# A change to a kernel

A Trainium2 kernel in raw Bass. Each change is traced through the code before it is run; then its result is given, and at the end why.

## The inputs

From the reference program:

~~~python
D_MODEL = 1024
BATCH = 1
SEQ = 256
DEPTH = 2
N_A_LAYERS = DEPTH // 2
N_B_LAYERS = DEPTH - N_A_LAYERS
N_DENSE = (DEPTH + 1) // 2
N_MOE = DEPTH // 2
D_RNN = D_MODEL
N_LRU_BLOCKS = 8
LRU_BW = D_RNN // N_LRU_BLOCKS
CONV_W = 4
LRU_C = 8.0
N_HEADS = 16
HEAD_DIM = 64
D_ATTN = N_HEADS * HEAD_DIM
Q_BLOCK = 128
D_FF = 2816
N_EXPERTS = 8
TOP_K = 2
D_EXP = 3584
EPS = 1e-6
kernel_name = "yoco_rglru_fox_moe_hybrid"
_drawn_inputs = setup_inputs
def setup_inputs(seed: int = 0) -> dict:
    key = jax.random.key(seed)
    ks = jax.random.split(key, 24)
    f32 = jnp.float32
    def nrm(k, shape, fan_in):
        return jax.random.normal(k, shape, f32) * (fan_in ** -0.5)
    x = jax.random.normal(ks[0], (BATCH, SEQ, D_MODEL), f32)
    norm_g = 1.0 + 0.02 * jax.random.normal(ks[1], (DEPTH, 2, D_MODEL), f32)
    lru_w_in = nrm(ks[2], (N_A_LAYERS, D_MODEL, 2 * D_RNN), D_MODEL)
    lru_conv_w = nrm(ks[3], (N_A_LAYERS, CONV_W, D_RNN), CONV_W)
    lru_conv_b = 0.02 * jax.random.normal(ks[4], (N_A_LAYERS, D_RNN), f32)
    lru_gate_w = nrm(ks[5], (N_A_LAYERS, 2, N_LRU_BLOCKS, LRU_BW, LRU_BW), LRU_BW)
    lru_gate_b = 0.1 * jax.random.normal(ks[6], (N_A_LAYERS, 2, D_RNN), f32)
    u = jax.random.uniform(ks[7], (N_A_LAYERS, D_RNN), f32, minval=0.9, maxval=0.999)
    s = u ** (1.0 / LRU_C)
    lru_lambda = jnp.log(s) - jnp.log1p(-s)
    lru_w_out = nrm(ks[8], (N_A_LAYERS, D_RNN, D_MODEL), D_RNN)
    kv_norm_g = 1.0 + 0.02 * jax.random.normal(ks[9], (D_MODEL,), f32)
    w_kvf = nrm(ks[10], (D_MODEL, 2 * D_ATTN + N_HEADS), D_MODEL)
    b_f = 3.0 + 0.5 * jax.random.normal(ks[11], (N_HEADS,), f32)
    fox_w_qg = nrm(ks[12], (N_B_LAYERS, D_MODEL, 2 * D_ATTN), D_MODEL)
    fox_w_o = nrm(ks[13], (N_B_LAYERS, D_ATTN, D_MODEL), D_ATTN)
    mlp_w_gu = nrm(ks[14], (N_DENSE, D_MODEL, 2 * D_FF), D_MODEL)
    mlp_w_down = nrm(ks[15], (N_DENSE, D_FF, D_MODEL), D_FF)
    moe_router = nrm(ks[16], (N_MOE, D_MODEL, N_EXPERTS), D_MODEL)
    moe_w_gu = nrm(ks[17], (N_MOE, N_EXPERTS, D_MODEL, 2 * D_EXP), D_MODEL)
    moe_w_down = nrm(ks[18], (N_MOE, N_EXPERTS, D_EXP, D_MODEL), D_EXP)
    final_norm_g = 1.0 + 0.02 * jax.random.normal(ks[19], (D_MODEL,), f32)
    return {"x": x, "norm_g": norm_g, "lru_w_in": lru_w_in, "lru_conv_w": lru_conv_w,
            "lru_conv_b": lru_conv_b, "lru_gate_w": lru_gate_w, "lru_gate_b": lru_gate_b,
            "lru_lambda": lru_lambda, "lru_w_out": lru_w_out, "kv_norm_g": kv_norm_g,
            "w_kvf": w_kvf, "b_f": b_f, "fox_w_qg": fox_w_qg, "fox_w_o": fox_w_o,
            "mlp_w_gu": mlp_w_gu, "mlp_w_down": mlp_w_down, "moe_router": moe_router,
            "moe_w_gu": moe_w_gu, "moe_w_down": moe_w_down, "final_norm_g": final_norm_g}
def setup_inputs(seed=0):
    import zlib
    import numpy as np
    out = dict(_drawn_inputs(seed))
    spreads = {}
    factors = {'kv_norm_g': 3.728, 'final_norm_g': 2.83}
    for name, (base, spread) in spreads.items():
        noise = np.random.default_rng([zlib.crc32(name.encode()), seed]).standard_normal(out[name].shape)
        drawn = base * np.exp(spread * noise) if base else spread * noise
        out[name] = __import__('jax').numpy.asarray(drawn.astype(out[name].dtype))
    for name, factor in factors.items():
        out[name] = (out[name] * factor).astype(out[name].dtype)
    return out
~~~

## The kernel

This version passes the check below. Parts that the changes do not touch are left out, as marked.

~~~python
from contextlib import ExitStack
import concourse.bass as bass
from concourse import mybir
P = 128
D = 1024
T = 256
NT = T // P
KD = D // P
NHEADS = 16
HD = D // NHEADS
D_FF = 2816
D_EXP = 3584
NE = 8
EPS = 1e-6
# ... lines 15 to 17 left out
UW = 2048
RAW = 6
SPL = 3
LEAD = SPL - 1
HALF = D // 2
PS = 4
NPH = NHEADS // 2
# ... lines 25 to 32 stand in the diff
NPAIR = 4
WIDE = 1024
# ... lines 35 to 45 left out
R_NORM, R_KVN, R_CB, R_CW, R_GB, R_LAM, R_END = 0, 32, 40, 48, 80, 96, 104
def yoco_kernel(nc, x_in, norm_g, lru_w_in, lru_conv_w, lru_conv_b, lru_gate_w, lru_gate_b, lru_lambda,
                lru_w_out, kv_norm_g, w_kvf, b_f, fox_w_qg, fox_w_o, mlp_w_gu, mlp_w_down,
                moe_router, moe_w_gu, moe_w_down, final_norm_g, out):
    f32, f32r, bf16, i32 = mybir.dt.float32, mybir.dt.float32r, mybir.dt.bfloat16, mybir.dt.int32
    ALU, ACT, AX = mybir.AluOpType, mybir.ActivationFunctionType, mybir.AxisListType
    ctx = ExitStack()
    with ctx:
        def sb(name, shape, dt=f32, into=ctx):
            return into.enter_context(nc.sbuf_tensor(name, shape, dt))
        def sem(name):
            return ctx.enter_context(nc.semaphore(name))
        raw = sb("raw", [P, RAW, UW])
        w_hi = sb("w_hi", [P, SPL, UW], f32r)
        w_lo = sb("w_lo", [P, SPL, UW], f32r)
        act_hi = sb("act_hi", [P, KD, T], f32r)
        act_lo = sb("act_lo", [P, KD, T], f32r)
        alt_hi = sb("alt_hi", [P, KD, T], f32r)
        alt_lo = sb("alt_lo", [P, KD, T], f32r)
        x = sb("x", [P, NT, D])
        xs = sb("xs", [P, NT, D])
        ident = sb("ident", [P, P])
        ones = sb("ones", [P, T])
        upto = sb("upto", [P, P])
        before = sb("before", [P, P])
# ... lines 71 to 73 left out
        cols = sb("cols", [P, R_END])
# ... lines 75 to 79 left out
        bf_col = sb("bf_col", [NHEADS, 1])
        head_1 = sb("head_1", [P, NHEADS])
        ss = sb("ss", [P, 4, NT])
        msq = sb("msq", [P, 4, NT])
        rstd = sb("rstd", [P, 4, NT])
        neghalf = sb("neghalf", [P, NT])
# ... lines 86 to 120 left out
            k_T = sb("k_T", [P, KD, T], f32, att)
            q_T = sb("q_T", [P, KD, T], f32, att)
            v_sb = sb("v_sb", [P, NT, D], f32, att)
            f_s = sb("f_s", [NHEADS, 8, T], f32, att)
            c_neg = sb("c_neg", [P, T], f32r, att)
            c_sel = sb("c_sel", [P, NPH, P], f32r, att)
# ... lines 127 to 131 left out
            hid_hi = sb("hid_hi", [P, 2, 512], f32r, ffn)
            hid_lo = sb("hid_lo", [P, 2, 512], f32r, ffn)
            silu = sb("silu", [P, WIDE], f32, ffn)
            hid = sb("hid", [P, WIDE], f32, ffn)
# ... lines 136 to 143 left out
        banks2 = [ctx.enter_context(nc.psum_tensor(f"bank{2 * i}_{2 * i + 1}", [P, WIDE], f32)) for i in range(4)]
# ... lines 145 to 149 left out
        bank = [banks2[i // 2][:, (i % 2) * 512:(i % 2 + 1) * 512] for i in range(8)]
# ... lines 151 to 153 left out
        hi_done, lo_done, unit_used = sem("hi_done"), sem("lo_done"), sem("unit_used")
        x0_loaded, x1_loaded, rows_loaded, bf_loaded, gatew_loaded = (sem(n) for n in ("x0_loaded", "x1_loaded", "rows_loaded", "bf_loaded", "gatew_loaded"))
        first_hi, first_lo, rstd0_ready, msq0_ready = sem("first_hi"), sem("first_lo"), sem("rstd0_ready"), sem("msq0_ready")
        smallw_loaded, gfin_loaded, stored = (sem(n) for n in ("smallw_loaded", "gfin_loaded", "stored"))
        blank, consts = sem("blank"), sem("consts")
        rows_T, cols_ready = sem("rows_T"), sem("cols_ready")
# ... lines 160 to 165 stand in the diff
        sig_done, loga_ready, decay_done, bx_done, sqrt_done, gelu_done = (sem(n) for n in ("sig_done", "loga_ready", "decay_done", "bx_done", "sqrt_done", "gelu_done"))
        yl_ready, alt_hi_done, alt_lo_done, x_added = (sem(n) for n in ("yl_ready", "alt_hi_done", "alt_lo_done", "x_added"))
        silu_done, h_done, hid_hi_done, hid_lo_done = (sem(n) for n in ("silu_done", "h_done", "hid_hi_done", "hid_lo_done"))
        f_done, f_abs, f_exp, c_blank, c_ready, c_hi_done, c_lo_done, c_sel_ready = (sem(n) for n in ("f_done", "f_abs", "f_exp", "c_blank", "c_ready", "c_hi_done", "c_lo_done", "c_sel_ready"))
        k_ready, v_ready, q_ready, tg_ready = (sem(n) for n in ("k_ready", "v_ready", "q_ready", "tg_ready"))
# ... lines 171 to 183 left out
        def square(w, col_half, k_half):
            return w.rearrange("(k p) n -> p k n", p=P)[:, 4 * k_half:4 * k_half + 4, HALF * col_half:HALF * col_half + HALF]
        w_in, w_out, w_gu, w_dn = lru_w_in[0], lru_w_out[0], mlp_w_gu[0], mlp_w_down[0]
        w_qg, w_o = fox_w_qg[0], fox_w_o[0]
        dn_v = w_dn.rearrange("(k p) n -> p k n", p=P)
# ... lines 189 to 201 left out
        def _(sp):
            def load(u, n, width, src):
                if not (isinstance(n, int) and u + RAW * n < RAW):
                    sp.wait_ge(lo_done, units(u, n) - RAW + 1)
                dst = raw[:, u % RAW, :].rearrange("p (k n) -> p k n", n=width)
                sp.dma_start(dst, src).then_inc(raw_full[u % RAW], 16)
# ... lines 208 to 217 left out
            with sp.Fori(0, (PAIRS - 1) // 2) as i:
                for m in range(2):
                    u = U_FF + 2 + 3 * m
# ... lines 221 to 231 stand in the diff
                load(U_O + c, 0, HALF, square(w_o, c % 2, c // 2))
# ... lines 233 to 258 left out
        def _(pool):
# ... lines 260 to 271 left out
            g.affine_select(out=before[:], in_=ones[:, 0:P], compare_op=ALU.is_ge, fill=0.0, base=-1,
# ... lines 273 to 284 stand in the diff
                g.tensor_scalar(msq[:, 0, t:t + 1], ss[:, 0, t:t + 1], 1.0 / D, EPS, ALU.mult, ALU.add).then_inc(msq0_ready, 1)
                pool.wait_ge(msq0_ready, t + 1)
                g.tensor_tensor(rstd[:, 0, t:t + 1], msq[:, 0, t:t + 1], neghalf[:, 0:1], ALU.pow).then_inc(ready, 1)
# ... lines 288 to 298 stand in the diff
            pool.dma_start(gmoe_bc[:], norm_g[1, 1].partition_broadcast(P)).then_inc(gmoe_loaded, 16)
# ... lines 300 to 321 left out
            g.tensor_tensor(zeros[:, 0:2], neghalf[:], neghalf[:], ALU.add).then_inc(y_most_stored, 1)
            pool.wait_ge(y_most_stored, 1)
            for t in range(NT):
# ... lines 325 to 331 stand in the diff
            def split_hi(u, n=0):
                act.wait_ge(raw_full[u % RAW], raw_count(u, n))
                if not (isinstance(n, int) and u + RAW * n < SPL):
                    act.wait_ge(unit_used, units(u, n) - SPL + 1)
# ... lines 336 to 350 stand in the diff
                             (R_CW, lru_conv_w[0].rearrange("w (c p) -> (w c) p", p=P)),
# ... lines 352 to 355 left out
            squares(0)
            act.wait_ge(raw_full[0], raw_count(0, 0))
# ... lines 358 to 364 stand in the diff
            def last_tap(u):
                act.wait_ge(unit_used, u + 1)
# ... lines 367 to 427 left out
            a.activation(wf_hi[:], wf_raw[:], ACT.Copy).then_inc(small_hi, 1)
# ... lines 429 to 488 stand in the diff
                    act.wait_ge(pv_done, i)
                a.activation(prob_T[:], banks2[1][:].rearrange("p (e n) -> p e n", e=2)[:, :, 0:3 * P], ACT.Copy).then_inc(pt_ready, 1)
# ... lines 491 to 611 left out
        def _(dve):
            v = nc.vector
            chain = [0]
            def link(ins):
                chain[0] += 1
                ins.then_inc(link_v, 1)
                dve.wait_ge(link_v, chain[0])
            def split_lo(u, n=0):
                dve.wait_ge(hi_done, units(u, n) + 1)
                v.tensor_tensor(w_lo[:, u % SPL, :], raw[:, u % RAW, :], w_hi[:, u % SPL, :].bitcast(f32),
                                ALU.subtract).then_inc(lo_done, 1)
# ... lines 623 to 639 stand in the diff
                link(v.tensor_tensor(s(3), s(2), s(4), ALU.mult))
                link(v.tensor_tensor(s(4), s(3), s(3), ALU.mult))
            def log1p_series(s, powers):
                for n in powers:
                    if n == 15:
                        link(v.tensor_scalar(s(5), s(4), 1.0 / n, None, ALU.mult))
                    else:
                        link(v.scalar_tensor_tensor(out=s(5), in0=s(5), scalar=1.0 / n, in1=s(4), op0=ALU.add, op1=ALU.mult))
            def log_sigmoid(s, z_min, out_scale, out):
# ... lines 649 to 659 stand in the diff
            link(v.tensor_copy(cols[:], bank[7][:, 0:R_END]))
            lam = cols[:, R_LAM:R_LAM + KD]
# ... lines 662 to 665 left out
            for t, ready in enumerate((rstd0_ready, rstd_ready)):
                dve.wait_ge(ready, 1)
# ... lines 668 to 677 stand in the diff
                part = slice(2 * c, 2 * c + 2)
                dve.wait_ge(gelu_done, c + 1)
                v.tensor_tensor(gelu[:, part, :], gelu[:, part, :], rc[:, part, :], ALU.mult).then_inc(yl_ready, 1)
            def gated_lo(c):
                part = slice(2 * c, 2 * c + 2)
# ... lines 683 to 756 left out
            v.tensor_tensor(wf_lo[:], wf_raw[:], wf_hi[:].bitcast(f32), ALU.subtract).then_inc(small_lo, 1)
            router_gain = cols[:, R_NORM + 3 * KD:R_NORM + 4 * KD].rearrange("p (c o) -> p c o", o=1)
            v.tensor_tensor(rt_g[:], rt_raw[:], router_gain.to_broadcast([P, KD, NE]), ALU.mult).then_inc(small_lo, 1)
# ... lines 760 to 831 stand in the diff
                    dve.wait_ge(pt_done, i - 1)
# ... lines 833 to 838 left out
            def norms(i):
# ... lines 840 to 842 left out
                for e in range(2):
# ... lines 844 to 852 stand in the diff
                                       op0=ALU.mult, op1=ALU.add, accum_out=ms3[:, 1, t:t + 1]).then_inc(sq3_dve, 1)
# ... lines 854 to 1029 left out
            for half in range(2):
                for t in range(NT):
                    w = slice(HALF * half, HALF * half + HALF)
                    dve.wait_ge(scattered, 2 * half + t + 1)
                    last = v.scalar_tensor_tensor(out=x[:, t, w], in0=bank[2 * t + half], scalar=gate_l[:, t:t + 1], in1=x[:, t, w],
                                                  op0=ALU.mult, op1=ALU.add)
                    if half:
# ... lines 1037 to 1043 stand in the diff
                                       op0=ALU.mult, op1=ALU.mult).then_inc(out_ready, 1)
        @block.tensor
        def _(pe):
            t_ = nc.tensor
            def mm3(dst, l_hi, l_lo, r_hi, r_lo, start, stop):
                t_.matmul(dst, l_lo, r_hi, start=start, stop=False)
                t_.matmul(dst, l_hi, r_lo, start=False, stop=False)
                return t_.matmul(dst, l_hi, r_hi, start=False, stop=stop)
            def unit_ready(u, n=0):
                pe.wait_ge(lo_done, units(u, n) + 1)
            def stationary_unit(u, n, a_hi, a_lo, dst, first_count=None, between=None):
                if u == 0:
                    pe.wait_ge(first_lo, 1)
                else:
                    unit_ready(u, n)
                for f in range(2):
                    if f and between:
                        between()
                    for k in range(KD):
                        if first_count is not None and f == 0:
                            pe.wait_ge(act_lo_done, first_count + k + 1)
                            if u == 0 and k == KD // 2:
                                unit_ready(u)
                        w = slice(k * 256 + f * P, k * 256 + f * P + P)
                        last = mm3(dst[:, f * T:(f + 1) * T], w_hi[:, u % SPL, w], w_lo[:, u % SPL, w],
                                   a_hi[:, k, :], a_lo[:, k, :], k == 0, k == KD - 1)
                last.then_inc(unit_used, 1)
            def moving_unit(u, a_hi, a_lo, k_half, dst, before_k=None):
                unit_ready(u)
                for k in range(4):
                    kk = 4 * k_half + k
                    if before_k:
                        before_k(kk)
                    for t in range(NT):
                        w = slice(k * 512, k * 512 + 512)
                        last = mm3(dst[t][:], a_hi[:, kk, t * P:(t + 1) * P], a_lo[:, kk, t * P:(t + 1) * P],
                                   w_hi[:, u % SPL, w], w_lo[:, u % SPL, w], kk == 0, kk == KD - 1)
                last.then_inc(unit_used, 1)
            def moving_unit_by_t(u, a_hi, a_lo, k_half, dst, half_done, before_k=None, between=None):
                unit_ready(u)
                for t in range(NT):
                    if t and between:
                        between()
                    for k in range(4):
                        kk = 4 * k_half + k
                        if before_k and t == 0:
                            before_k(kk)
                        w = slice(k * 512, k * 512 + 512)
# ... lines 1092 to 1114 stand in the diff
                if c == 0:
                    pe.wait_ge(gatew_loaded, 16)
# ... lines 1117 to 1126 left out
            for u in range(8):
                if u >= 4:
                    pe.wait_ge(xc_ready, 2 * (u - 4) + 2)
# ... lines 1130 to 1144 stand in the diff
                pe.wait_ge(hid_lo_done, p + 1)
                for k in range(2):
                    for t in range(NT):
                        h = slice(k * T + t * P, k * T + (t + 1) * P)
                        for half in range(2):
                            w = slice(k * D + half * HALF, k * D + half * HALF + HALF)
# ... lines 1151 to 1159 stand in the diff
                    u = U_FF + 3 * m - 1
                    pe.wait_ge(h_done, 2 * i + m - 1)
                    ff_gate_up(u, i, m)
                    ff_down(u + 2, i, 2 * i + m - 1, m - 1, False, False)
# ... lines 1164 to 1186 stand in the diff
            pe.wait_ge(v_ready, 4)
# ... lines 1188 to 1406 left out
~~~

## The check

Each version is built for the chip and then run in the instruction-level simulator with its race detector on. The run must end, and the outputs must be finite and agree with the reference within bounds. A version can fail by a data race, a semaphore race, a deadlock, NaN or inf, wrong values, a read of memory that it has not written, or a refusal by the build. The simulator fills memory that was never written with NaN and refuses most reads of bytes that still belong to an earlier tile.

## Change 1, to the kernel above

~~~diff
--- before.py
+++ after.py
@@ -25,8 +25,8 @@
 U_XB, U_GB, U_OUT = 0, 4, 8
 PAIRS = D_FF // (2 * P)
 U_FF = 12
-U_K = U_FF + 3 * PAIRS
-U_V, U_Q, U_G, U_O = U_K + 4, U_K + 8, U_K + 12, U_K + 16
+U_V = U_FF + 3 * PAIRS
+U_K, U_Q, U_G, U_O = U_V + 4, U_V + 8, U_V + 12, U_V + 16
 U_MOE = U_O + 4
 JU = 42
 J6 = JU // RAW
@@ -160,6 +160,7 @@
         small_hi, small_lo = sem("small_hi"), sem("small_lo")
         lam_abs, lam_exp = sem("lam_abs"), sem("lam_exp")
         sq_act, sq_dve, msq_ready, rstd_ready, xs_ready = (sem(n) for n in ("sq_act", "sq_dve", "msq_ready", "rstd_ready", "xs_ready"))
+        ms_ready, rms_ready, xs_act_ready, w_part, d_part, hT_done = (sem(n) for n in ("ms_ready", "rms_ready", "xs_act_ready", "w_part", "d_part", "hT_done"))
         norm_T, act_hi_done, act_lo_done = sem("norm_T"), sem("act_hi_done"), sem("act_lo_done")
         link_v = sem("link_v")
         tap_ready, xc_ready, gates_done, half_ready = (sem(n) for n in ("tap_ready", "xc_ready", "gates_done", "half_ready"))
@@ -221,11 +222,11 @@
                     load(u, i, 256, cols256(w_gu, 2 * i + 1 + m))
                     load(u + 1, i, 256, cols256(w_gu, 2 * i + 1 + m + PAIRS))
                     load(u + 2, i, D, dn_v[:, bass.ds(4 * i + 2 * m, 2), :])
-            load(U_K - 1, 0, D, dn_v[:, 2 * PAIRS - 2:2 * PAIRS, :])
+            load(U_V - 1, 0, D, dn_v[:, 2 * PAIRS - 2:2 * PAIRS, :])
+            for c in range(4):
+                load(U_V + c, 0, HALF, square(w_kvf[:, D:2 * D], c // 2, c % 2))
             for c in range(4):
                 load(U_K + c, 0, 256, cols256(w_kvf, c))
-            for c in range(4):
-                load(U_V + c, 0, HALF, square(w_kvf[:, D:2 * D], c // 2, c % 2))
             for c in range(8):
                 load(U_Q + c, 0, 256, cols256(w_qg, c))
             for c in range(4):
@@ -273,12 +274,10 @@
                             pattern=[[1, P]], channel_multiplier=-1).then_inc(consts, 1)
             g.affine_select(out=mask2[:, P:2 * P], in_=mask2[:, P:2 * P], compare_op=ALU.is_ge, fill=NEG, base=0,
                             pattern=[[-1, P]], channel_multiplier=1).then_inc(consts, 1)
-            def norm_scale(n):
-                pool.wait_ge(sq_act, n + 1)
-                pool.wait_ge(sq_dve, n + 1)
-                g.tensor_scalar(msq[:, n, :], ss[:, n, :], 1.0 / D, EPS, ALU.mult, ALU.add).then_inc(msq_ready, 1)
-                pool.wait_ge(msq_ready, n)
-                g.tensor_tensor(rstd[:, n, :], msq[:, n, :], neghalf[:], ALU.pow).then_inc(rstd_ready, 1)
+            def inverse_rms(n):
+                for t in range(NT):
+                    pool.wait_ge(ms_ready, 2 * (n - 1) + t + 1)
+                    g.tensor_tensor(rstd[:, n, t:t + 1], msq[:, n, t:t + 1], neghalf[:, 0:1], ALU.pow).then_inc(rms_ready, 1)
             g.memset(zeros[:], 0.0).then_inc(zeros_ready, 1)
             for t, (squared, ready) in enumerate(((sq_act, rstd0_ready), (sq_dve, rstd_ready))):
                 pool.wait_ge(squared, 1)
@@ -288,11 +287,13 @@
             pool.dma_start(wf_raw[:], w_kvf.rearrange("(k p) n -> p k n", p=P)[:, :, 2 * D:]).then_inc(smallw_loaded, 16)
             pool.dma_start(rt_raw[:], moe_router[0].rearrange("(k p) n -> p k n", p=P)).then_inc(smallw_loaded, 16)
             pool.dma_start(bf_col[:], b_f.rearrange("(h o) -> h o", o=1)).then_inc(bf_loaded, 16)
-            norm_scale(1)
+            inverse_rms(1)
             pool.wait_ge(zeros_ready, 1)
+            pool.wait_ge(unit_used, U_FF + 5)
             for b in range(ROWS // P):
                 pool.dma_start(tok_rows[b * P:(b + 1) * P, :], zeros[:]).then_inc(tok_blank, 16)
-            norm_scale(2)
+            inverse_rms(2)
+            pool.wait_ge(unit_used, U_K + 1)
             for b in range(ROWS // P):
                 pool.dma_start(y_rows[b * P:(b + 1) * P, :], zeros[:]).then_inc(y_blank, 16)
             pool.wait_ge(s_done, NPH)
@@ -325,7 +326,11 @@
                 for c, into in enumerate((xs, xs_g)):
                     g.indirect_dma_start(out=into[:, t, :], out_offset=None, in_=y_rows[:, :],
                                          in_offset=bass.IndirectOffsetOnAxis(ap=row_i[:, c, t:t + 1], axis=0)).then_inc(y_back[t][c], 16)
-            norm_scale(3)
+            pool.wait_ge(sq_act, 2)
+            pool.wait_ge(sq_dve, 2)
+            g.tensor_scalar(msq[:, 3, :], ss[:, 3, :], 1.0 / D, EPS, ALU.mult, ALU.add).then_inc(msq_ready, 1)
+            pool.wait_ge(msq_ready, 1)
+            g.tensor_tensor(rstd[:, 3, :], msq[:, 3, :], neghalf[:], ALU.pow).then_inc(rstd_ready, 1)
         @block.scalar
         def _(act):
             a = nc.scalar
@@ -336,15 +341,22 @@
                 a.activation(w_hi[:, u % SPL, :], raw[:, u % RAW, :], ACT.Copy).then_inc(hi_done, 1)
             def squares(n):
                 a.activation(xs[:, 0, :], x[:, 0, :], ACT.Square, accum_out=ss[:, n, 0:1]).then_inc(sq_act, 1)
-            def norm_hi(m, gain, hi, lo_before=None):
+            def norm_hi(gain, hi):
                 for c in range(KD):
-                    if lo_before is not None:
-                        if c % 2 == 0:
-                            act.wait_ge(act_lo_done, lo_before + c + 2)
-                    elif c % 2 == 0:
-                        act.wait_ge(norm_T, 4 * m + c // 2 + 1)
+                    if c % 2 == 0:
+                        act.wait_ge(norm_T, c // 2 + 1)
                     a.activation(hi[:, c, :], bank[c // 2][:, (c % 2) * T:(c % 2 + 1) * T], ACT.Copy,
                                  scale=cols[:, gain + c:gain + c + 1]).then_inc(act_hi_done, 1)
+            def block_hi(n, t, gain, hi):
+                for c in range(KD):
+                    if c % 2 == 0:
+                        act.wait_ge(norm_T, 4 + 8 * (n - 1) + 4 * t + c // 2 + 1)
+                    lo = (c % 2) * T + t * P
+                    a.activation(hi[:, c, t * P:(t + 1) * P], bank[4 + c // 2][:, lo:lo + P], ACT.Copy,
+                                 scale=cols[:, gain + c:gain + c + 1]).then_inc(act_hi_done, 1)
+            def scale_half(n):
+                act.wait_ge(rms_ready, 2 * n)
+                a.activation(xs[:, 1, HALF:], x[:, 1, HALF:], ACT.Copy, scale=rstd[:, n, 1:2]).then_inc(xs_act_ready, 1)
             for row, src in ((R_NORM, norm_g.rearrange("l s (c p) -> (l s c) p", p=P)),
                              (R_KVN, kv_norm_g.rearrange("(c p) -> c p", p=P)),
                              (R_CB, lru_conv_b[0].rearrange("(c p) -> c p", p=P)),
@@ -358,7 +370,7 @@
             a.activation(w_hi[:, 0, 0:UW // 2], raw[:, 0, 0:UW // 2], ACT.Copy).then_inc(first_hi, 1)
             a.activation(w_hi[:, 0, UW // 2:], raw[:, 0, UW // 2:], ACT.Copy).then_inc(hi_done, 1)
             act.wait_ge(cols_ready, 1)
-            norm_hi(0, R_NORM, act_hi)
+            norm_hi(R_NORM, act_hi)
             split_hi(1)
             act.wait_ge(lam_abs, 1)
             a.activation(lam_s[:, 1, :], lam_s[:, 0, :], ACT.Exp, scale=-1.0).then_inc(lam_exp, 1)
@@ -429,60 +441,66 @@
             split_hi(11)
             split_hi(12)
             split_hi(13)
-            act.wait_ge(x_added, 3)
-            squares(1)
-            norm_hi(1, R_NORM + KD, act_hi)
+            block_hi(1, 0, R_NORM + KD, act_hi)
+            scale_half(1)
+            block_hi(1, 1, R_NORM + KD, act_hi)
             split_hi(U_FF + LEAD)
             def ff_silu(u_gate, n, p, m):
                 act.wait_ge(unit_used, units(u_gate, n) + 1)
-                if not (isinstance(p, int) and p == 0):
-                    act.wait_ge(h_done, p)
+                act.wait_ge(h_done, p)
                 a.activation(silu[:, 0:512], bank[4 + 2 * (m % 2)][:], ACT.Silu).then_inc(silu_done, 1)
             def ff_hid(p, m):
                 act.wait_ge(h_done, p + 1)
                 a.activation(hid_hi[:, m % 2, :], hid[:, 0:512], ACT.Copy).then_inc(hid_hi_done, 1)
-            ff_silu(U_FF, 0, 0, 0)
+            act.wait_ge(unit_used, U_FF + 1)
+            a.activation(silu[:, 0:512].rearrange("p (t n) -> p t n", t=NT),
+                         banks2[0][:].rearrange("p (t n) -> p t n", t=NT)[:, :, 0:256], ACT.Silu).then_inc(silu_done, 1)
             split_hi(U_FF + 1 + LEAD)
-            ff_hid(0, 0)
-            split_hi(U_FF + 2 + LEAD)
+            act.wait_ge(hT_done, 1)
+            a.activation(hid_hi[:, 0, :], bank[4][:], ACT.Copy).then_inc(hid_hi_done, 1)
             with act.Fori(0, (PAIRS - 1) // 2) as i:
                 for m in (1, 2):
                     u = U_FF + 3 * m - 1
                     p = 2 * i + m
+                    split_hi(u + LEAD, i)
                     ff_silu(u, i, p, m)
                     split_hi(u + 1 + LEAD, i)
                     act.wait_ge(unit_used, units(u, i))
                     ff_hid(p, m)
                     split_hi(u + 2 + LEAD, i)
-                    split_hi(u + 3 + LEAD, i)
-            act.wait_ge(x_added, 6)
-            squares(2)
-            norm_hi(2, R_KVN, alt_hi)
-            norm_hi(2, R_NORM + 2 * KD, act_hi, 2 * KD)
-            act.wait_ge(f_abs, 1)
-            a.activation(f_s[:, 2, :], f_s[:, 1, :], ACT.Exp, scale=-1.0).then_inc(f_exp, 1)
-            split_hi(U_K + LEAD)
+            split_hi(U_V + 1)
+            block_hi(2, 0, R_KVN, alt_hi)
+            split_hi(U_V + 2)
+            scale_half(2)
+            block_hi(2, 1, R_KVN, alt_hi)
             for k in range(1, 13):
-                if k == 6:
+                if k == 2:
+                    for c in range(KD):
+                        a.activation(act_hi[:, c, :], bank[4 + c // 2][:, (c % 2) * T:(c % 2 + 1) * T], ACT.Copy,
+                                     scale=cols[:, R_NORM + 2 * KD + c:R_NORM + 2 * KD + c + 1]).then_inc(act_hi_done, 1)
+                if k == 5:
+                    act.wait_ge(f_abs, 1)
+                    a.activation(f_s[:, 2, :], f_s[:, 1, :], ACT.Exp, scale=-1.0).then_inc(f_exp, 1)
+                if k == 9:
                     act.wait_ge(c_ready, 1)
                     act.wait_ge(c_blank, 1)
                     for row in (0, 64):
                         a.activation(c_neg[row:row + NHEADS, :], f_s[:, 0, :], ACT.Copy, scale=-1.0).then_inc(c_hi_done, 1)
-                if 1 <= k <= 4:
-                    act.wait_ge(unit_used, U_K + k)
-                    a.activation(k_T[:, 2 * k - 2:2 * k, :], bank[4 + (k - 1) % 2][:].rearrange("p (c n) -> p c n", c=2),
-                                 ACT.Copy).then_inc(k_ready, 1)
-                if k in (6, 8):
-                    half = (k - 6) // 2
-                    act.wait_ge(unit_used, U_K + k)
+                if k in (2, 4):
+                    half = (k - 2) // 2
+                    act.wait_ge(unit_used, U_V + k)
                     for t in range(NT):
                         a.activation(v_sb[:, t, HALF * half:HALF * half + HALF], bank[2 * half + t][:], ACT.Copy).then_inc(v_ready, 1)
+                if 5 <= k <= 8:
+                    act.wait_ge(unit_used, U_V + k)
+                    a.activation(k_T[:, 2 * (k - 5):2 * (k - 5) + 2, :], bank[4 + (k - 5) % 2][:].rearrange("p (c n) -> p c n", c=2),
+                                 ACT.Copy).then_inc(k_ready, 1)
                 if 9 <= k <= 12:
-                    act.wait_ge(unit_used, U_K + k)
+                    act.wait_ge(unit_used, U_V + k)
                     a.activation(q_T[:, 2 * (k - 9):2 * (k - 9) + 2, :], bank[4 + (k - 9) % 2][:].rearrange("p (c n) -> p c n", c=2),
                                  ACT.Copy, scale=HD ** -0.5).then_inc(q_ready, 1)
                 if k < 12:
-                    split_hi(U_K + k + LEAD)
+                    split_hi(U_V + k + LEAD)
             def probs_T(i):
                 act.wait_ge(pt_done, i + 1)
                 if i:
@@ -623,17 +641,45 @@
             def squares(n):
                 v.tensor_tensor_reduce(out=xs[:, 1, :], in0=x[:, 1, :], in1=x[:, 1, :], scale=1.0, scalar=0.0,
                                        op0=ALU.mult, op1=ALU.add, accum_out=ss[:, n, 1:2]).then_inc(sq_dve, 1)
-            def scale_x(n):
-                dve.wait_ge(rstd_ready, n + 1)
-                for t in range(NT):
-                    v.tensor_scalar(xs[:, t, :], x[:, t, :], rstd[:, n, t:t + 1], None, ALU.mult).then_inc(xs_ready, 1)
-            def norm_lo(i, gain, hi, lo, chunks=range(KD)):
+            def norm_lo(before, gain, hi, lo, first_bank=0, chunks=range(KD)):
                 for c in chunks:
                     if c % 2 == 0:
-                        dve.wait_ge(act_hi_done, KD * i + c + 2)
-                    v.scalar_tensor_tensor(out=lo[:, c, :], in0=bank[c // 2][:, (c % 2) * T:(c % 2 + 1) * T],
+                        dve.wait_ge(act_hi_done, before + c + 2)
+                    v.scalar_tensor_tensor(out=lo[:, c, :], in0=bank[first_bank + c // 2][:, (c % 2) * T:(c % 2 + 1) * T],
                                            scalar=cols[:, gain + c:gain + c + 1], in1=hi[:, c, :].bitcast(f32),
                                            op0=ALU.mult, op1=ALU.subtract).then_inc(act_lo_done, 1)
+            def block_lo(n, t, gain, hi, lo, chunks=range(KD)):
+                for c in chunks:
+                    if c % 2 == 0:
+                        dve.wait_ge(act_hi_done, KD + 16 * (n - 1) + 8 * t + c + 2)
+                    at = (c % 2) * T + t * P
+                    v.scalar_tensor_tensor(out=lo[:, c, t * P:(t + 1) * P], in0=bank[4 + c // 2][:, at:at + P],
+                                           scalar=cols[:, gain + c:gain + c + 1], in1=hi[:, c, t * P:(t + 1) * P].bitcast(f32),
+                                           op0=ALU.mult, op1=ALU.subtract).then_inc(act_lo_done, 1)
+            def mean_square(n, t, part, so_far, into, count_sem=None):
+                ins = v.tensor_tensor_reduce(out=xs[:, t, part], in0=x[:, t, part], in1=x[:, t, part], scale=1.0 / D, scalar=so_far,
+                                             op0=ALU.mult, op1=ALU.add, accum_out=into)
+                if count_sem is None:
+                    link(ins)
+                else:
+                    ins.then_inc(count_sem, 1)
+            def block0_norm(n):
+                dve.wait_ge(x_added, 4 * (n - 1) + 2)
+                mean_square(n, 0, slice(0, D), EPS, msq[:, n, 0:1], ms_ready)
+                dve.wait_ge(rms_ready, 2 * n - 1)
+                v.tensor_scalar(xs[:, 0, :], x[:, 0, :], rstd[:, n, 0:1], None, ALU.mult).then_inc(xs_ready, 1)
+            def block1_first_half(n):
+                dve.wait_ge(x_added, 4 * (n - 1) + 3)
+                mean_square(n, 1, slice(0, HALF), EPS, ss[:, n, 1:2])
+            def block1_second_half(n):
+                dve.wait_ge(x_added, 4 * (n - 1) + 4)
+                mean_square(n, 1, slice(HALF, D), ss[:, n, 1:2], msq[:, n, 1:2], ms_ready)
+            def block1_scale(n):
+                dve.wait_ge(rms_ready, 2 * n)
+                v.tensor_scalar(xs[:, 1, 0:HALF], x[:, 1, 0:HALF], rstd[:, n, 1:2], None, ALU.mult).then_inc(xs_ready, 1)
+            def add_half(t, half):
+                w = slice(HALF * half, HALF * half + HALF)
+                v.tensor_tensor(x[:, t, w], x[:, t, w], bank[2 * half + t][:], ALU.add).then_inc(x_added, 1)
             def log1p_ratio(s):
                 link(v.tensor_scalar(s(3), s(2), 2.0, None, ALU.add))
                 link(v.reciprocal(s(4), s(3)))
@@ -649,11 +695,6 @@
                 link(v.scalar_tensor_tensor(out=s(5), in0=s(5), scalar=1.0, in1=s(3), op0=ALU.add, op1=ALU.mult))
                 link(v.scalar_tensor_tensor(out=s(5), in0=s(5), scalar=-2.0, in1=z_min, op0=ALU.mult, op1=ALU.add))
                 link(v.tensor_scalar(out, s(5), out_scale, None, ALU.mult))
-            def add_to_x(count_sem, banks, halves=(0, 1)):
-                for t in range(NT):
-                    for half in halves:
-                        part = x[:, t, HALF * half:HALF * half + HALF]
-                        v.tensor_tensor(part, part, banks(t, half), ALU.add).then_inc(count_sem, 1)
             dve.wait_ge(x1_loaded, 16)
             squares(0)
             dve.wait_ge(rows_T, 1)
@@ -668,10 +709,10 @@
                 v.tensor_scalar(xs[:, t, :], x[:, t, :], rstd[:, 0, t:t + 1], None, ALU.mult).then_inc(xs_ready, 1)
             dve.wait_ge(first_hi, 1)
             v.tensor_tensor(w_lo[:, 0, 0:UW // 2], raw[:, 0, 0:UW // 2], w_hi[:, 0, 0:UW // 2].bitcast(f32), ALU.subtract).then_inc(first_lo, 1)
-            norm_lo(0, R_NORM, act_hi, act_lo, range(KD // 2))
+            norm_lo(0, R_NORM, act_hi, act_lo, 0, range(KD // 2))
             dve.wait_ge(hi_done, 1)
             v.tensor_tensor(w_lo[:, 0, UW // 2:], raw[:, 0, UW // 2:], w_hi[:, 0, UW // 2:].bitcast(f32), ALU.subtract).then_inc(lo_done, 1)
-            norm_lo(0, R_NORM, act_hi, act_lo, range(KD // 2, KD))
+            norm_lo(0, R_NORM, act_hi, act_lo, 0, range(KD // 2, KD))
             split_lo(1)
             split_lo(2)
             def gated(c):
@@ -760,72 +801,94 @@
             v.memset(top2[:], 3e38)
             split_lo(11)
             split_lo(12)
+            dve.wait_ge(w_part, 1)
+            add_half(0, 0)
+            dve.wait_ge(w_part, 2)
+            add_half(0, 1)
+            block0_norm(1)
             dve.wait_ge(unit_used, U_OUT + 3)
-            add_to_x(x_added, lambda t, half: bank[2 * half + t][:], (0,))
-            split_lo(13)
+            add_half(1, 0)
+            block1_first_half(1)
+            block_lo(1, 0, R_NORM + KD, act_hi, act_lo, range(0, 4))
             dve.wait_ge(unit_used, U_OUT + 4)
-            add_to_x(x_added, lambda t, half: bank[2 * half + t][:], (1,))
-            dve.wait_ge(x_added, 4)
-            squares(1)
-            scale_x(1)
-            norm_lo(1, R_NORM + KD, act_hi, act_lo)
+            add_half(1, 1)
+            block1_second_half(1)
+            block_lo(1, 0, R_NORM + KD, act_hi, act_lo, range(4, 8))
+            block1_scale(1)
+            block_lo(1, 1, R_NORM + KD, act_hi, act_lo)
+            split_lo(U_FF + 1)
             split_lo(U_FF + LEAD)
-            split_lo(U_FF + 1 + LEAD)
             def ff_hid(u_up, n, p, m):
                 dve.wait_ge(silu_done, p + 1)
                 dve.wait_ge(unit_used, units(u_up, n) + 1)
-                if not (isinstance(p, int) and p == 0):
-                    dve.wait_ge(hid_lo_done, p)
+                dve.wait_ge(hid_lo_done, p)
                 v.tensor_tensor(hid[:, 0:512], silu[:, 0:512], bank[5 + 2 * (m % 2)][:], ALU.mult).then_inc(h_done, 1)
                 dve.wait_ge(hid_hi_done, p + 1)
                 v.tensor_tensor(hid_lo[:, m % 2, :], hid[:, 0:512], hid_hi[:, m % 2, :].bitcast(f32), ALU.subtract).then_inc(hid_lo_done, 1)
-            ff_hid(U_FF + 1, 0, 0, 0)
-            split_lo(U_FF + 2 + LEAD)
+            dve.wait_ge(silu_done, 1)
+            dve.wait_ge(unit_used, U_FF + 2)
+            v.tensor_tensor(hid[:, 0:512].rearrange("p (t n) -> p t n", t=NT), silu[:, 0:512].rearrange("p (t n) -> p t n", t=NT),
+                            banks2[1][:].rearrange("p (t n) -> p t n", t=NT)[:, :, 0:256], ALU.mult).then_inc(h_done, 1)
+            split_lo(U_FF + 1 + LEAD)
+            dve.wait_ge(hid_hi_done, 1)
+            v.tensor_tensor(hid_lo[:, 0, :], bank[4][:], hid_hi[:, 0, :].bitcast(f32), ALU.subtract).then_inc(hid_lo_done, 1)
             with dve.Fori(0, (PAIRS - 1) // 2) as i:
                 for m in (1, 2):
                     u = U_FF + 3 * m - 1
+                    split_lo(u + LEAD, i)
                     split_lo(u + 1 + LEAD, i)
                     ff_hid(u + 1, i, 2 * i + m, m)
                     split_lo(u + 2 + LEAD, i)
-                    split_lo(u + 3 + LEAD, i)
-            dve.wait_ge(unit_used, U_K)
-            add_to_x(x_added, lambda t, half: bank[2 * half + t][:])
-            dve.wait_ge(x_added, 8)
-            squares(2)
-            scale_x(2)
-            norm_lo(2, R_KVN, alt_hi, alt_lo)
-            norm_lo(3, R_NORM + 2 * KD, act_hi, act_lo)
-            v.memset(c_neg[:].bitcast(i32), 0).then_inc(c_blank, 1)
-            dve.wait_ge(f_done, 1)
-            dve.wait_ge(bf_loaded, 16)
-            link(v.tensor_scalar(f_s[:, 0, :], bank[6][0:NHEADS, 0:T], bf_col[:, 0:1], None, ALU.add))
-            v.scalar_tensor_tensor(out=f_s[:, 1, :], in0=f_s[:, 0, :], scalar=-1.0, in1=f_s[:, 0, :], op0=ALU.mult,
-                                   op1=ALU.max).then_inc(f_abs, 1)
-            link(v.tensor_scalar(f_s[:, 6, :], f_s[:, 0, :], 0.0, None, ALU.min))
-            split_lo(U_K + LEAD)
+            dve.wait_ge(d_part, 1)
+            add_half(0, 0)
+            add_half(0, 1)
+            block0_norm(2)
+            dve.wait_ge(d_part, 2)
+            add_half(1, 0)
+            block1_first_half(2)
+            block_lo(2, 0, R_KVN, alt_hi, alt_lo, range(0, 2))
+            dve.wait_ge(unit_used, U_V)
+            add_half(1, 1)
+            block_lo(2, 0, R_KVN, alt_hi, alt_lo, range(2, 4))
+            split_lo(U_V + 1)
+            block1_second_half(2)
+            block_lo(2, 0, R_KVN, alt_hi, alt_lo, range(4, 8))
+            block1_scale(2)
+            split_lo(U_V + 2)
+            block_lo(2, 1, R_KVN, alt_hi, alt_lo)
             f_step = lambda n: f_s[:, n, :]
             for k in range(1, 12):
-                if k == 1:
+                if k == 2:
+                    norm_lo(5 * KD, R_NORM + 2 * KD, act_hi, act_lo, 4)
+                    v.memset(c_neg[:].bitcast(i32), 0).then_inc(c_blank, 1)
+                if k in (3, 4):
+                    e = k - 3
+                    part = slice(64 * e, 64 * e + 64)
+                    of_pair = head_1[part, :].rearrange("p (i e) -> p i e", e=2)[:, :, e:e + 1]
+                    v.tensor_copy(c_sel[part, :, :], of_pair.to_broadcast([64, NPH, P])).then_inc(c_sel_ready, 1)
+                if k == 5:
+                    dve.wait_ge(f_done, 1)
+                    dve.wait_ge(bf_loaded, 16)
+                    link(v.tensor_scalar(f_s[:, 0, :], bank[6][0:NHEADS, 0:T], bf_col[:, 0:1], None, ALU.add))
+                    v.scalar_tensor_tensor(out=f_s[:, 1, :], in0=f_s[:, 0, :], scalar=-1.0, in1=f_s[:, 0, :], op0=ALU.mult,
+                                           op1=ALU.max).then_inc(f_abs, 1)
+                    link(v.tensor_scalar(f_s[:, 6, :], f_s[:, 0, :], 0.0, None, ALU.min))
+                if k == 6:
                     dve.wait_ge(f_exp, 1)
                     log1p_ratio(f_step)
-                if k == 2:
-                    log1p_series(f_step, (15, 13, 11, 9))
-                if k == 3:
-                    log1p_series(f_step, (7, 5, 3))
-                if k == 4:
+                    log1p_series(f_step, (15, 13))
+                if k == 7:
+                    log1p_series(f_step, (11, 9, 7, 5))
+                if k == 8:
+                    log1p_series(f_step, (3,))
                     log_sigmoid(f_step, f_s[:, 6, :], 1.0, f_s[:, 7, :])
                     v.tensor_tensor_scan(f_s[:, 0, :], ones[0:NHEADS, :], f_s[:, 7, :], 0.0, ALU.mult, ALU.add).then_inc(c_ready, 1)
-                if k == 7:
+                if k == 10:
                     dve.wait_ge(c_hi_done, 2)
                     for row in (32, 96):
                         v.scalar_tensor_tensor(out=c_neg[row:row + NHEADS, :], in0=f_s[:, 0, :], scalar=-1.0,
                                                in1=c_neg[0:NHEADS, :].bitcast(f32), op0=ALU.mult, op1=ALU.subtract).then_inc(c_lo_done, 1)
-                if k in (8, 9):
-                    e = k - 8
-                    part = slice(64 * e, 64 * e + 64)
-                    of_pair = head_1[part, :].rearrange("p (i e) -> p i e", e=2)[:, :, e:e + 1]
-                    v.tensor_copy(c_sel[part, :, :], of_pair.to_broadcast([64, NPH, P])).then_inc(c_sel_ready, 1)
-                split_lo(U_K + k + LEAD)
+                split_lo(U_V + k + LEAD)
             def maxima(i):
                 dve.wait_ge(s_done, i + 1)
                 if i >= 2:
@@ -844,9 +907,6 @@
                     for t, cut in enumerate((slice(0, P), slice(P, 3 * P))):
                         last = v.tensor_scalar(prob[:, b + e, cut], prob[:, b + e, cut], pinv[:, b + e, t:t + 1], None, ALU.mult)
                 last.then_inc(p_norm, 1)
-            def add_half(t, half):
-                w = slice(HALF * half, HALF * half + HALF)
-                v.tensor_tensor(x[:, t, w], x[:, t, w], bank[2 * half + t][:], ALU.add).then_inc(x_added, 1)
             def square_rest(t):
                 dve.wait_ge(x_added, 11 + t)
                 v.tensor_tensor_reduce(out=xs[:, t, HALF:], in0=x[:, t, HALF:], in1=x[:, t, HALF:], scale=1.0 / D, scalar=ms3[:, 0, t:t + 1],
@@ -1037,7 +1097,7 @@
                         last.then_inc(x_final, 1)
             dve.wait_ge(x_final, 2)
             squares(3)
-            dve.wait_ge(rstd_ready, 4)
+            dve.wait_ge(rstd_ready, 2)
             dve.wait_ge(gfin_loaded, 16)
             for t in range(NT):
                 v.scalar_tensor_tensor(out=xs[:, t, :], in0=x[:, t, :], scalar=rstd[:, 3, t:t + 1], in1=gfin_bc[:],
@@ -1092,23 +1152,46 @@
                         last = mm3(dst[t][:], a_hi[:, kk, t * P:(t + 1) * P], a_lo[:, kk, t * P:(t + 1) * P],
                                    w_hi[:, u % SPL, w], w_lo[:, u % SPL, w], kk == 0, kk == KD - 1)
                     last.then_inc(unit_used if t else half_done, 1)
+            def moving_part(u, t, a_hi, a_lo, k_half, dst, before_k=None, pause=None):
+                unit_ready(u)
+                for k in range(4):
+                    kk = 4 * k_half + k
+                    if before_k:
+                        before_k(kk)
+                    if pause and k == 3:
+                        pause()
+                    w = slice(k * 512, k * 512 + 512)
+                    last = mm3(dst[:], a_hi[:, kk, t * P:(t + 1) * P], a_lo[:, kk, t * P:(t + 1) * P],
+                               w_hi[:, u % SPL, w], w_lo[:, u % SPL, w], kk == 0, kk == KD - 1)
+                return last
             def keep_warm(n, b=7):
                 for _ in range(n):
                     t_.matmul(bank[b][:, 0:T], ones[:, 0:P], ones[:], start=True, stop=True)
-            def transpose_x(n):
+            def transpose_x():
                 for t in range(NT):
-                    pe.wait_ge(xs_ready, 2 * n + t + 1)
+                    pe.wait_ge(xs_ready, t + 1)
                     for c in range(KD):
                         dst = bank[c // 2][:, (c % 2) * T + t * P:(c % 2) * T + (t + 1) * P]
                         last = t_.transpose(dst, xs[:, t, c * P:(c + 1) * P], ident[:])
                         if t == NT - 1 and c % 2:
                             last.then_inc(norm_T, 1)
+            def transpose_block(n, t):
+                pe.wait_ge(xs_ready, 2 * n + t + 1)
+                if t:
+                    pe.wait_ge(act_lo_done, KD + 16 * (n - 1) + KD)
+                for c in range(KD):
+                    if t and c == KD // 2:
+                        pe.wait_ge(xs_act_ready, n)
+                    at = (c % 2) * T + t * P
+                    last = t_.transpose(bank[4 + c // 2][:, at:at + P], xs[:, t, c * P:(c + 1) * P], ident[:])
+                    if c % 2:
+                        last.then_inc(norm_T, 1)
             pe.wait_ge(consts, 5)
             keep_warm(4, 6)
             pe.wait_ge(rows_loaded, 6 * 16)
             t_.transpose(bank[7][:, 0:R_END], rows[0:R_END, :], ident[0:R_END, 0:R_END]).then_inc(rows_T, 1)
             keep_warm(2, 6)
-            transpose_x(0)
+            transpose_x()
             pe.wait_ge(cols_ready, 1)
             def lru_gates(c):
                 pe.wait_ge(xc_ready, c + 1)
@@ -1130,15 +1213,24 @@
                 stationary_unit(u, 0, act_hi, act_lo, bank[4 + u % 4], 0 if u == 0 else None,
                                 (lambda: two_gates(u - 2)) if 2 <= u <= 5 else None)
             pe.wait_ge(sig_done, 2 * KD)
-            for c in range(4):
-                moving_unit(U_OUT + c, alt_hi, alt_lo, c // 2, [bank[2 * (c % 2)], bank[2 * (c % 2) + 1]],
-                            (lambda kk: pe.wait_ge(alt_lo_done, kk // 2 + 1)) if c % 2 == 0 else None)
+            gated_ready = lambda kk: pe.wait_ge(alt_lo_done, kk // 2 + 1)
+            moving_unit(U_OUT, alt_hi, alt_lo, 0, bank[0:2], gated_ready)
+            moving_unit(U_OUT + 1, alt_hi, alt_lo, 0, bank[2:4])
+            moving_part(U_OUT + 2, 0, alt_hi, alt_lo, 1, bank[0], gated_ready).then_inc(w_part, 1)
+            moving_part(U_OUT + 3, 0, alt_hi, alt_lo, 1, bank[2]).then_inc(w_part, 1)
+            moving_part(U_OUT + 2, 1, alt_hi, alt_lo, 1, bank[1]).then_inc(unit_used, 1)
             pe.wait_ge(gelu_done, 4)
-            keep_warm(7)
-            pe.wait_ge(x_added, 4)
-            transpose_x(1)
-            def ff_gate_up(u, n, m, first_count=None):
-                stationary_unit(u, n, act_hi, act_lo, bank[4 + 2 * (m % 2)], first_count)
+            moving_part(U_OUT + 3, 1, alt_hi, alt_lo, 1, bank[3], None, lambda: transpose_block(1, 0)).then_inc(unit_used, 1)
+            def first_pair_part(u, t, dst):
+                unit_ready(u)
+                for k in range(KD):
+                    pe.wait_ge(act_lo_done, KD + KD * t + k + 1)
+                    w = slice(k * 256, k * 256 + 256)
+                    last = mm3(dst[:, 0:256], act_hi[:, k, t * P:(t + 1) * P], act_lo[:, k, t * P:(t + 1) * P],
+                               w_hi[:, u % SPL, w], w_lo[:, u % SPL, w], k == 0, k == KD - 1)
+                return last
+            def ff_gate_up(u, n, m):
+                stationary_unit(u, n, act_hi, act_lo, bank[4 + 2 * (m % 2)])
                 stationary_unit(u + 1, n, act_hi, act_lo, bank[5 + 2 * (m % 2)])
             def ff_down(u, n, p, m, first, last_one):
                 unit_ready(u, n)
@@ -1151,9 +1243,18 @@
                             last = mm3(bank[2 * half + t][:], hid_hi[:, m % 2, h], hid_lo[:, m % 2, h],
                                        w_hi[:, u % SPL, w], w_lo[:, u % SPL, w], first and k == 0, last_one and k == 1)
                 last.then_inc(unit_used, 1)
-            ff_gate_up(U_FF, 0, 0, KD)
-            ff_gate_up(U_FF + 2, 0, 1)
-            pe.wait_ge(act_lo_done, 2 * KD)
+            first_pair_part(U_FF, 0, bank[0])
+            transpose_block(1, 1)
+            first_pair_part(U_FF, 1, bank[1]).then_inc(unit_used, 1)
+            first_pair_part(U_FF + 1, 0, bank[2])
+            first_pair_part(U_FF + 1, 1, bank[3]).then_inc(unit_used, 1)
+            stationary_unit(U_FF + 2, 0, act_hi, act_lo, bank[6])
+            pe.wait_ge(h_done, 1)
+            for t in range(NT):
+                for k in range(2):
+                    last = t_.transpose(bank[4][:, k * T + t * P:k * T + (t + 1) * P], hid[:, t * 256 + k * P:t * 256 + (k + 1) * P], ident[:])
+            last.then_inc(hT_done, 1)
+            stationary_unit(U_FF + 3, 0, act_hi, act_lo, bank[7])
             ff_down(U_FF + 4, 0, 0, 0, True, False)
             with pe.Fori(0, (PAIRS - 3) // 2) as i:
                 for m in (2, 3):
@@ -1164,23 +1265,43 @@
             u = U_FF + 3 * (PAIRS - 1) - 1
             pe.wait_ge(h_done, PAIRS - 2)
             ff_gate_up(u, 0, PAIRS - 1)
-            ff_down(u + 2, 0, PAIRS - 2, PAIRS - 2, False, False)
-            ff_down(u + 3, 0, PAIRS - 1, PAIRS - 1, False, True)
-            keep_warm(9)
-            pe.wait_ge(x_added, 8)
-            transpose_x(2)
+            def ff_down_part(u, p, t, final, pause=None):
+                unit_ready(u)
+                pe.wait_ge(hid_lo_done, p + 1)
+                for half in range(2):
+                    for k in range(2):
+                        if pause and half and k:
+                            pause()
+                        h = slice(k * T + t * P, k * T + (t + 1) * P)
+                        w = slice(k * D + half * HALF, k * D + half * HALF + HALF)
+                        last = mm3(bank[2 * half + t][:], hid_hi[:, p % 2, h], hid_lo[:, p % 2, h],
+                                   w_hi[:, u % SPL, w], w_lo[:, u % SPL, w], False, final and k == 1)
+                        if pause and k and not half:
+                            last.then_inc(d_part, 1)
+                return last
+            ff_down_part(U_V - 2, PAIRS - 2, 0, False)
+            ff_down_part(U_V - 1, PAIRS - 1, 0, True).then_inc(d_part, 1)
+            ff_down_part(U_V - 2, PAIRS - 2, 1, False).then_inc(unit_used, 1)
+            pe.wait_ge(h_done, PAIRS)
+            ff_down_part(U_V - 1, PAIRS - 1, 1, True, lambda: transpose_block(2, 0)).then_inc(unit_used, 1)
+            def kv_ready(t):
+                return lambda kk: pe.wait_ge(act_lo_done, 3 * KD + KD * t + kk + 1)
+            moving_part(U_V, 0, alt_hi, alt_lo, 0, bank[0], kv_ready(0))
+            moving_part(U_V + 1, 0, alt_hi, alt_lo, 1, bank[0], kv_ready(0))
+            transpose_block(2, 1)
+            moving_part(U_V, 1, alt_hi, alt_lo, 0, bank[1], kv_ready(1)).then_inc(unit_used, 1)
+            moving_part(U_V + 1, 1, alt_hi, alt_lo, 1, bank[1], kv_ready(1)).then_inc(unit_used, 1)
+            for c in (2, 3):
+                moving_unit(U_V + c, alt_hi, alt_lo, c % 2, bank[2:4])
             pe.wait_ge(small_lo, 2)
+            pe.wait_ge(act_lo_done, 6 * KD)
             for k in range(KD):
-                pe.wait_ge(act_lo_done, 2 * KD + k + 1)
                 last = mm3(bank[6][0:NHEADS, 0:T], wf_hi[:, k, :], wf_lo[:, k, :], alt_hi[:, k, :], alt_lo[:, k, :], k == 0, k == KD - 1)
             last.then_inc(f_done, 1)
             for c in range(4):
                 if c >= 2:
                     pe.wait_ge(k_ready, c - 1)
                 stationary_unit(U_K + c, 0, alt_hi, alt_lo, bank[4 + c % 2])
-            pe.wait_ge(act_lo_done, 4 * KD)
-            for c in range(4):
-                moving_unit(U_V + c, alt_hi, alt_lo, c % 2, [bank[2 * (c // 2)], bank[2 * (c // 2) + 1]])
             for c in range(4):
                 pe.wait_ge(k_ready if c < 2 else q_ready, 3 + c if c < 2 else c - 1)
                 stationary_unit(U_Q + c, 0, act_hi, act_lo, bank[4 + c % 2])
~~~

### Trace

1. Hunks in order.
   - Unit order: V now precedes K, so U_V=45, U_K=49, U_Q=53, U_G=57, U_O=61. Loads match.
   - Six semaphores are new.
   - Pool: `inverse_rms` per block, `unit_used` waits before the blanking DMAs, final norm counts 2/2/1.
   - ACT: `block_hi`, `scale_half`, first pair's silu from banks 0-1, splits shifted, V/K/Q evacuation reordered.
   - DVE: `block_lo`, `mean_square`, halves of x, first pair from banks 2-3, f steps moved.
   - PE: `moving_part`, `transpose_block` into banks 4-7, token-major first pair, split last downs, V before f and K.

2. Output projection. Units 8 and 9 open banks 0-1 and 2-3 with kk=0. Unit 10 t=0 closes bank 0 (`w_part` 1), unit 11 t=0 closes bank 2 (2), unit 10 t=1 closes bank 1 (`unit_used` 11), unit 11 t=1 closes bank 3 (12). `add_half(t, half)` reads `bank[2 * half + t]`: 0, 2, 1, 3, each after its own signal. Could unit 11 starve? `split_hi(11)` needs `unit_used` 9 and `split_hi(12)` needs 10; both come from units 8 and 9, so DVE reaches its `w_part` wait.

3. Norm n=1. DVE waits `x_added` 2, raises `ms_ready` 1; Pool raises `rms_ready` 1; DVE scales and raises `xs_ready` 3, which `transpose_block(1, 0)` awaits. It pauses an open group in bank 3 but writes banks 4-7 after `gelu_done` 4. A transpose's flag clears only its own bank. Block 1 first half is closed by `link(ins)` before `ss[:, n, 1:2]` is used as a scalar; second half gives `ms_ready` 2, `rms_ready` 2. ACT then overwrites `xs[:, 1, HALF:]` after `act.wait_ge(rms_ready, 2 * n)`, hence after DVE's scratch write. The Trainium skill's VectorE page says DRAIN does not make a same-engine read-after-write safe; x_added, link and rms waits cover these reads.

4. Counts. `norm_T`: 4 after layer 0, then 8, 12, 16, 20; waits `4 + 8*(n-1) + 4*t + c//2 + 1` end on exactly those. `act_hi_done`: 8, 16, 24, 32, 40, 48; DVE's waits start at 8, 16, 24, 32 and `norm_lo(5 * KD` at 40. `act_lo_done` follows the same series. Transpose t=1 waits for 16 and 32, so it cannot write a bank still being read for t=0. Later users of these three, if any, are left out.

5. First FF pair. Bank 0 is free because `xs_ready` 3 followed its add; banks 1-3 because `transpose_block(1, 1)` waited for `xs_ready` 4. `first_pair_part` waits 9..16, then 17..24. Each output is 256 columns of tokens by features; ACT and DVE read columns 0:256 of each bank. hid position t*256+k*128 is transposed to bank 4 column k*256+t*128, the layout `h` reads. All 512 columns are written. Bank 4's previous readers finished by `act_lo_done` 24.

6. Does the transpose wait deadlock? PE finishes unit 14 then waits `h_done` 1. DVE needs `silu_done` 1, `unit_used` 14 and `split_lo(14)`; the latter needs `split_hi(14)` at `unit_used` 12. All are earlier. DVE then does split 15 while ACT awaits `hT_done`, having already issued split 15. No cycle.

7. Loop. i=0,m=1: splits 16,17,18; m=2: 19,20,21; i=1,m=1: 22,23,24; last i=4,m=2: u=41, splits 43,44,45. Split 16 needs `unit_used` 14. Split 19 needs 17, which is down of pair 0, needing `hid_lo_done` 1 and lo 16. Pair 2's gate in bank 4 follows that down, so both readers of the transposed hid are closed. `hid` is overwritten only after `hid_lo_done` 1, which follows `hT_done`. Mid trip i=2,m=1: u=26, split 28 needs 26, down unit 25. Steady.

8. Last downs. Units 43 and 44, t=0, finish banks 0 and 2: `d_part` 1. Unit 43 t=1 gives `unit_used` 44. Unit 44 t=1 gives `d_part` 2 after bank 1, pauses, then finishes bank 3 at 45. The pause awaits `xs_ready` 5, from DVE after `d_part` 1 and Pool's `rms_ready` 3. Pool's preceding wait, `unit_used` 17, passed long before. `h_done` 11 frees banks 4-5 and earlier 6-7.

9. V. Split 46 needs 44, split 47 needs 45: both available. PE waits `act_lo_done` 25..32 for t=0 and 33..40 for t=1. DVE's `block1_scale(2)` follows split 46, so unit 46 t=0 can run. Bank 0 holds V columns 0:512 over both k halves; bank 1 its t=1; banks 2-3 the other half. V evacuates at 47 and 49, correct.

10. Does removing `lo_before` expose banks 4-7? At k=2 ACT reads them again for act_hi. Before that it waits `unit_used` 46 for split 48, which proves unit 45 t=1 done and `act_lo_done` at least 36. DVE may still have chunks 4..7 in banks 6 and 7. Both accesses are reads, so data cannot be altered by order, but the PSUM page says a simultaneous ScalarE and VectorE read in one bank and quadrant collides. No semaphore closes it. In time, ACT must finish a 2048-element split, about 1.9 µs, and four 256-column copies before bank 6; DVE has four 128-column operations, which started while PE was still on unit 45. Overlap looks very unlikely.

11. f, K, Q. PE waits `act_lo_done` 48, supplied by DVE k=2; then f in bank 6 is free. DVE k=5 waits `f_done`, after split 51; ACT k=5 waits `f_abs`, then reads K at `unit_used` 50. PE K c=2 needs `k_ready` 1, from ACT k=5. Exp at k=5, DVE log from k=6, `c_ready` at k=8, ACT k=9, DVE k=10: no cycle. Q c=0 waits `k_ready` 3, c=1 waits 4, matching the banks. Attention buffers are first written after `unit_used` 45, past all hid reads.

12. Final norm: `sq_act`, `sq_dve` reach 2 with squares(3), `rstd_ready` goes 1 then 2, matching DVE's wait. `x_added` is still 8 after layer 2, so the later 11+t stands.

13. The riskiest new access is ACT's k=2 read of banks 6-7 beside `block_lo(2, 1)`: read against read, separated by time and not by a semaphore. Bytes, counts and waits otherwise close, notably by `pe.wait_ge(act_lo_done, 6 * KD)`. A pass is the forecast, with a bank conflict as the leading alternative.

Verdict before the run: it passes the check (chance of passing: 77 in 100).

### Result

The version failed with a data race.

~~~text
PsumBankConflict: PSUM bank conflict (core 0): Activation READ(bank6_7) and the earlier DVE READ(bank6_7) both use PSUM bank 6, partitions 0-31, and nothing orders them: the earlier instruction is DVE instruction #219 and engine Activation is only synchronized with DVE instructions through #217.
Prior Instruction I-3116 : DVE TensorScalarPtr out=[dt.float32r@alt_lo_set+1408:[[2048, 128], [1, 128]]] in=[dt.float32@bank6_7_set+384:[[1024, 128], [1, 128]], dt.float32@cols_set+37:[[104, 128], [1, 1]], dt.float32@alt_hi_set+1408:[[2048, 128], [1, 128]]] op0=AluOpType.mult reverse0=False op1=AluOpType.subtract reverse1=False apply_transpose=False is_tensor_scalar_addr=False is_scalar_tensor_tensor=True is_tensor_tensor_scan=False negate_second_output=False  update:S[act_lo_done]++1
Current Instruction I-1324 : ACT Activation out=[dt.float32r@act_hi_set+1024:[[2048, 128], [1, 256]]] in=[dt.float32@bank6_7_set:[[1024, 128], [1, 256]], 0, dt.float32@cols_set+20:[[104, 128], [1, 1]], 0] func=ActivationFunctionType.Copy  update:S[act_hi_done]++1
~~~

## Trying a fix

Step 10 found this: DVE #219 is `block_lo(2, 1)` at c=5, reading bank 6 at 384; ACT reads it for `act_hi` at 1024, c=4, synchronized only through #217, count 36. A per-bank `act_lo_done` wait restores the deleted `lo_before` guard where the read stands.

~~~diff
--- before.py
+++ after.py
@@ -477,4 +477,6 @@
                 if k == 2:
                     for c in range(KD):
+                        if c % 2 == 0:
+                            act.wait_ge(act_lo_done, 4 * KD + c + 2)
                         a.activation(act_hi[:, c, :], bank[4 + c // 2][:, (c % 2) * T:(c % 2 + 1) * T], ACT.Copy,
                                      scale=cols[:, R_NORM + 2 * KD + c:R_NORM + 2 * KD + c + 1]).then_inc(act_hi_done, 1)
~~~

The waits ask for 34, 36, 38 and 40, so both `block_lo(2, 1)` reads of each bank end before ACT reads it. Their increments need only `act_hi_done` up to 40, raised before the k loop, so no cycle arises. Counts 41 to 48 come later on DVE itself and cannot race with the waits. The remaining risk is a second conflict hidden behind this one, in the attention code that is left out. Chance of passing: 88 in 100.

The patched version passed the check.

The run confirms that the per-bank waits cure the fault. Those for 38 and 40 do it, for banks 6 and 7; ACT already knew of count 36 through `unit_used` 46, so those for 34 and 36 add no order. The run did not show how often the two reads would overlap, and the patched version was not run on a chip. It keeps the V-before-K order and the block-wise norm. What it gives up is only the overlap of ACT's copy with DVE's reads in one bank. The second conflict that the forecast feared in left-out code did not appear.

## Why change 1 failed

The deciding rule is the Trainium skill's PSUM page: ScalarE and VectorE may not use one bank and quadrant together, reads included. On a chip an overlap raises `PSUM_COLLISION` and returns wrong read data. Before the change, `act.wait_ge(act_lo_done, lo_before + c + 2)` held each of ACT's second reads, those for `act_hi`, behind DVE's reads of the same bank.

The trace in hindsight. Step 10 found the pair, the count 36 and the missing semaphore, then let it go: "Overlap looks very unlikely." It assumed that estimated durations can stand in for an order. The check fails a version when "nothing orders them", so the trace's own "No semaphore closes it" already decided the case.

Step 13 repeats the error: it accepts two reads "separated by time and not by a semaphore", and so demotes a missing order to an alternative. The counts in steps 4 and 9 hold on recount; the patched version rests on them.

To carry over. When a change deletes a wait between ScalarE and VectorE reads of one PSUM bank, recount which VectorE instruction ScalarE still knows to be finished; where both reads touch one 32-partition quadrant, a gap there is a conflict unless VectorE's read is ordered after ScalarE's, and estimated timing does not close it.
